# A change to a kernel

A Trainium2 kernel in raw Bass for eight cores. Each change is traced through the code before it is run; then its result is given, and at the end why.

## The inputs

From the reference program:

~~~python
D_MODEL = 1024
BATCH = 1
SEQ = 16384
DEPTH = 1
HEAD_DIM = 64
ATTN_GROUPS = ((128, 1), (512, 4), (2048, 16))
HEADS_PER_GROUP = 4
N_ATTN_HEADS = HEADS_PER_GROUP * len(ATTN_GROUPS)
ATTN_WIDTH = N_ATTN_HEADS * HEAD_DIM
ATTN_OUT_WIDTH = HEADS_PER_GROUP * HEAD_DIM
POOL_WINDOWS = (2, 4, 8, 16)
POOL_GROUP_WIDTH = D_MODEL // 16
POOL_WIDTH = POOL_GROUP_WIDTH * len(POOL_WINDOWS)
N_BRANCHES = 2
IN_WIDTH = 3 * ATTN_WIDTH + POOL_WIDTH + N_BRANCHES * D_MODEL
FFN_HIDDEN = -(-8 * D_MODEL // (3 * 256)) * 256
ROPE_THETA = 10000.0
EPS = 1e-6
NEG_INF = -1e30
kernel_name = "hybrid_dilated_attn_pool_gated_swiglu"
def setup_inputs(seed: int = 0) -> dict:
    key = jax.random.key(seed)
    ks = jax.random.split(key, 13)
    f32 = jnp.float32
    def w(k, shape, fan_in):
        return jax.random.normal(k, shape, f32) * (fan_in ** -0.5)
    def gain(k, n):
        return 1.0 + 0.1 * jax.random.normal(k, (DEPTH, n), f32)
    return {
        "x": jax.random.normal(ks[0], (BATCH, SEQ, D_MODEL), f32),
        "g_pre_mix": gain(ks[1], D_MODEL),
        "w_in": w(ks[2], (DEPTH, D_MODEL, IN_WIDTH), D_MODEL),
        "w_pool_mix": w(ks[3], (DEPTH, len(POOL_WINDOWS), POOL_GROUP_WIDTH, POOL_GROUP_WIDTH), POOL_GROUP_WIDTH),
        "pool_scale": gain(ks[4], POOL_WIDTH),
        "w_proj_attn": w(ks[5], (DEPTH, ATTN_OUT_WIDTH, D_MODEL), ATTN_OUT_WIDTH),
        "w_proj_pool": w(ks[6], (DEPTH, POOL_WIDTH, D_MODEL), POOL_WIDTH),
        "w_out": w(ks[7], (DEPTH, D_MODEL, D_MODEL), D_MODEL),
        "g_post_mix": gain(ks[8], D_MODEL),
        "g_pre_ffn": gain(ks[9], D_MODEL),
        "w_gate_up": w(ks[10], (DEPTH, D_MODEL, 2 * FFN_HIDDEN), D_MODEL),
        "w_down": w(ks[11], (DEPTH, FFN_HIDDEN, D_MODEL), FFN_HIDDEN),
        "g_post_ffn": gain(ks[12], D_MODEL),
    }
~~~

## The kernel

This version passes the check below. Parts that the changes do not touch are left out, as marked.

~~~python
import numpy as np
import concourse.bass as bass
import concourse.mybir as mybir
from concourse.bass_utils import run_bass_kernel_spmd
F32 = mybir.dt.float32
BF16 = mybir.dt.bfloat16
AF = mybir.ActivationFunctionType
ALU = mybir.AluOpType
NCORES = 8
S = 16384
D = 1024
T = S // NCORES
NT = T // 128
HT = 2048
FF = 2816
NJ = FF // 128
EPS = 1e-6
KB = 1024
# ... lines 19 to 24 left out
class Eng:
# ... lines 26 to 32 left out
    def wait(self, *evs):
        for ev in evs:
            if ev is None:
                continue
            if isinstance(ev, (list, tuple)):
                self.wait(*ev)
                continue
            key = id(ev.sem)
            if self.seen.get(key, 0) >= ev.val:
                continue
            self.seen[key] = ev.val
            sem, val = ev.sem, ev.val
            self.meta.append(("wait", id(sem), val))
            self.ops.append(lambda e, sem=sem, val=val: e.wait_ge(sem, val))
    def op(self, fn, waits=(), signal=True):
        self.wait(*waits)
        if signal:
            self.count += 1
            sem, val = self.sem, self.count
            self.meta.append(("inc", id(sem), 1))
            self.ops.append(lambda e, fn=fn, sem=sem: fn(e).then_inc(sem, 1))
            return Ev(sem, val)
        self.ops.append(lambda e, fn=fn: fn(e))
        return None
    def last(self):
        return Ev(self.sem, self.count) if self.count else None
    def dma(self, out, in_, dsem, waits=(), **kw):
        self.wait(*waits)
        dsem.count += 16
        sem = dsem.sem
        self.meta.append(("inc", id(sem), 16))
        self.ops.append(lambda e, out=out, in_=in_, sem=sem, kw=kw: e.dma_start(out=out, in_=in_, **kw).then_inc(sem, 16))
        return Ev(sem, dsem.count)
# ... lines 66 to 69 left out
class Prog:
# ... lines 71 to 76 left out
        self.sp = Eng("sync")
# ... lines 78 to 88 left out
    def dsem(self, name):
        return DSem(self.new_sem(name))
    def sb(self, name, shape, dtype, off):
        esz = 2 if dtype == BF16 else 4
        n = 1
        for s_ in shape[1:]:
            n *= s_
        assert off % 32 == 0, (name, off)
        assert off + n * esz <= ARENA_BYTES, (name, off, n * esz)
        self.nsb += 1
        return self.nc.alloc_sbuf_tensor_at("%s_%d" % (name, self.nsb), list(shape), dtype, offset=ARENA_BASE + off)
    def barrier(self):
        evs = [e.last() for e in self.cengs]
        for e in self.engs:
            e.wait(*evs)
    def check_deadlock(self):
# ... lines 105 to 107 left out
        while progress:
            progress = False
            for e in self.engs:
                while pos[e.name] < len(e.meta):
                    kind, sid, val = e.meta[pos[e.name]]
                    if kind == "wait":
                        if semv.get(sid, 0) >= val:
# ... lines 115 to 118 left out
                    else:
                        semv[sid] = semv.get(sid, 0) + val
# ... lines 121 to 125 left out
    def run(self):
        self.check_deadlock()
        nc = self.nc
        with nc.Block() as block:
# ... lines 130 to 138 left out
            def _(e):
# ... lines 140 to 142 left out
            def _(e):
# ... lines 144 to 146 left out
            def _(e):
# ... lines 148 to 151 left out
ARENA_BASE = 18432
ARENA_BYTES = 229376 - ARENA_BASE
class Ring:
    def __init__(self, items):
        self.items = list(items)
        self.free = [None] * len(self.items)
        self.i = 0
    def get(self):
        k = self.i % len(self.items)
        self.i += 1
        return k, self.items[k], self.free[k]
    def release(self, k, ev):
        self.free[k] = ev
def build_program(taps=(), stop_after=None):
    nc = bass.Bass("TRN2", target_bir_lowering=False)
    def din(name, shape, dt=F32):
        return nc.dram_tensor(name, list(shape), dt, kind="ExternalInput").ap()
    xh = din("xh", [HT, D])
    xo = din("xo", [T, D])
    wq_d = din("wq", [6, 128, 8, 128])
    wk_d = din("wk", [6, 128, 8, 128])
    wv_d = din("wv", [3, 128, 8, 256])
    wu_d = din("wu", [2, 128, 8, 128])
    wg_d = din("wg", [8, 128, 2, 8, 128])
    wmix_d = din("wmix", [4, 64, 64])
    wpa_d = din("wpa", [128, 2, D])
    sel_d = din("sel", [64, 2, 128])
    wpp_d = din("wpp", [128, 2, D])
    wout_d = din("wout", [128, 8, D])
    wgu_d = din("wgu", [NJ, 128, 2, 8, 128])
    wdn_d = din("wdn", [128, NJ, D])
    gpre_d = din("gpre", [128, 8])
    gffn_d = din("gffn", [128, 8])
    gpost_d = din("gpost", [128, D])
    gfin_d = din("gfin", [128, D])
# ... lines 187 to 194 stand in the diff
    out_d = nc.dram_tensor("out", [T, D], F32, kind="ExternalOutput").ap()
    x1s_d = nc.dram_tensor("x1s", [T, D], F32, kind="Internal").ap()
    tap_d = {}
    for name, shape, dt in taps:
        tap_d[name] = nc.dram_tensor("tap_" + name, list(shape), dt, kind="ExternalOutput").ap()
    P = Prog(nc)
    pe, act, dve, pool, sp = P.pe, P.act, P.dve, P.pool, P.sp
    d_tap = P.dsem("d_tap")
    def tap(name, ap):
        if name not in tap_d:
            return
        P.barrier()
        nd = len(tap_d[name].shape)
        idx = tuple(slice(None) for _ in range(nd))
        evt = sp.dma(tap_d[name][idx], ap, d_tap)
        for e_ in P.engs:
            e_.wait(evt)
    def finish():
        P.barrier()
# ... lines 214 to 216 left out
    pscm = nc.psum_tensor("ps", [128, 8, 512], F32)
    ps = pscm.__enter__()
    bank_free = [None] * 8
# ... lines 220 to 225 left out
    ident = P.sb("ident", [128, 128], BF16, take(256))
    rotm = P.sb("rotm", [128, 128], BF16, take(256))
    masks = P.sb("masks", [128, 4, 512], BF16, take(4096))
    gpre = P.sb("gpre", [128, 8], F32, take(32))
# ... lines 230 to 233 left out
    uh = P.sb("uh", [128, 2, 16], F32, take(128))
    ssA = P.sb("ssA", [128, 48], F32, take(192))
    msA = P.sb("msA", [128, 48], F32, take(192))
    rsA = P.sb("rsA", [128, 48], F32, take(192))
    nhalf = P.sb("nhalf", [128, 1], F32, take(64))
    onesf = P.sb("onesf", [128, 64], F32, take(256))
    wmixb = P.sb("wmixb", [128, 2, 128], BF16, take(512))
    assert o <= 6 * KB + 512, o
    o = 7 * KB
    R_HT = take(32 * KB)
    R_K = take(35328)
    R_Q = take(24 * KB)
    R_V = take(69 * 4 * 66 * 2)
    R_W = take(24 * KB)
    R_WS = take(8 * KB)
    R_ST = take(17 * KB)
# ... lines 250 to 256 stand in the diff
          P.sb("kT2", [128, 2, 4096], BF16, R_K + 8704 + 10240)]
    KOFF = [1920, 1536, 0]
    qT = P.sb("qT", [128, 6, 2048], BF16, R_Q)
    vA = P.sb("vA", [128, 69, 4, 66], BF16, R_V)
    d_c = P.dsem("d_const")
    act.dma(gpre[:, :], gpre_d[:, :], d_c)
    act.dma(gffn[:, :], gffn_d[:, :], d_c)
    act.dma(pscale[:, :], pscale_d[:, :], d_c)
    act.dma(invw[:, :], invw_d[:, :], d_c)
    ev_const = act.dma(invc[:, :, :], invc_d[:, :, :], d_c)
    ev_ms1 = dve.op(lambda e: e.memset(nhalf[:, :], -0.5))
    ev_ms2 = dve.op(lambda e: e.memset(onesf[:, :], 1.0))
    ev_ms3 = dve.op(lambda e: e.memset(vA[:, 48:69, :, 64:66], 1.0))
    ev_ms4 = dve.op(lambda e: e.memset(wmixb[:, :, :], 0.0))
    pool.wait(ev_ms1)
    dve.wait(ev_const)
# ... lines 273 to 316 stand in the diff
        if rstd_mode["act"]:
            e1 = act.op(lambda e: e.activation(out=msA[:, col:col + 1], in_=ssA[:, col:col + 1], func=AF.Sqrt, scale=1.0 / D, bias=EPS), waits=[ev_ss])
            return dve.op(lambda e: e.reciprocal(out=rsA[:, col:col + 1], in_=msA[:, col:col + 1]), waits=[e1])
        e1 = pool.op(lambda e: e.tensor_scalar(out=msA[:, col:col + 1], in0=ssA[:, col:col + 1], scalar1=1.0 / D, scalar2=EPS,
# ... lines 321 to 331 stand in the diff
        jl = junks if jl is None else jl
        st = junk_st if st is None else st
        k = st["i"] % 2
        st["i"] += 1
        ev = act.op(lambda e: e.activation(out=jl[k][:, :], in_=in_ap, func=AF.Square, accum_out=ssA[:, col:col + 1]),
# ... lines 337 to 405 stand in the diff
        pe.wait(fr, bank_free[bank], *extra_waits)
        ev = None
        for k in range(8):
            ev = pe.op(lambda e, k=k: e.matmul(ps[:, bank, 0:n], lhsT=wfn(k), rhs=rhsfn(k), start=(k == 0), stop=(k == 7)),
# ... lines 410 to 495 stand in the diff
        pe.wait(fr, bank_free[bank], *extra_waits)
        ev = None
        for k in range(8):
            ev = pe.op(lambda e, k=k: e.matmul(ps[:, bank, 0:256], lhsT=tok_ap_fn(k), rhs=wv_tile[:, g, k, :], start=(k == 0), stop=(k == 7)),
                       signal=(k == 7))
        src = ps[:, bank, 0:256].rearrange("p (h d) -> p h d", h=4)
        vflip[0] += 1
        if evac == "act" or (evac is None and vflip[0] % 2):
            ev2 = act.op(lambda e: e.activation(out=vA[:, blk, :, 0:64], in_=src, func=AF.Copy), waits=[ev])
        else:
            ev2 = dve.op(lambda e: e.tensor_copy(out=vA[:, blk, :, 0:64], in_=src), waits=[ev])
        pj_ring.release(k_, ev2)
        bank_free[bank] = ev2
        return ev2
    def blk_idx(g, s_, m):
        if g == 0:
            return 48 if m == 0 else m - 1
# ... lines 513 to 591 stand in the diff
        ev_uhc.append(dve.op(lambda e, c=c: e.tensor_copy(out=X[:, c, 0:16], in_=uh[:, c, :])))
        for b in range(4):
            k_, bank, ev = proj_fm(lambda k, c=c: wu_t[c][:, k, :], lambda k, b=b: hT[:, k, b * 512:(b + 1) * 512], 512)
            ev2 = act.op(lambda e, c=c, b=b, bank=bank: e.activation(out=X[:, c, 16 + b * 512:16 + (b + 1) * 512], in_=ps[:, bank, 0:512], func=AF.Copy),
                         waits=[ev])
            pj_ring.release(k_, ev2)
            bank_free[bank] = ev2
    ev_X = act.last()
# ... lines 600 to 603 left out
    L = 2064
    pev = [ev_X] + ev_uhc
    engs2 = [dve, pool]
    for c in range(2):
        eng = engs2[c]
        e1 = eng.op(lambda e, c=c: e.tensor_tensor(out=Y[:, 1:L], in0=X[:, c, 1:L], in1=X[:, c, 0:L - 1], op=ALU.add), waits=pev)
        if c == 0:
            e2 = eng.op(lambda e: e.tensor_tensor(out=Z[64:128, 3:L], in0=Y[64:128, 3:L], in1=Y[64:128, 1:L - 2], op=ALU.add), waits=[e1])
            fin = [(0, 64, Y), (64, 128, Z)]
            elast = e2
        else:
            e2 = eng.op(lambda e: e.tensor_tensor(out=Z[:, 3:L], in0=Y[:, 3:L], in1=Y[:, 1:L - 2], op=ALU.add), waits=[e1])
            e3 = eng.op(lambda e: e.tensor_tensor(out=Y[:, 7:L], in0=Z[:, 7:L], in1=Z[:, 3:L - 4], op=ALU.add), waits=[e2])
            e4 = eng.op(lambda e: e.tensor_tensor(out=Z[64:128, 15:L], in0=Y[64:128, 15:L], in1=Y[64:128, 7:L - 8], op=ALU.add), waits=[e3])
# ... lines 618 to 631 left out
        v_block(wvr, 0, lambda k, n=n: hT[:, k, n * 128:(n + 1) * 128], blk_idx(0, 0, 1 + n), evac="act")
    for rho in range(4):
        for n1 in range(4):
            v_block(wvr, 1, lambda k, rho=rho, n1=n1: hT[:, k, 512 * n1 + rho:512 * (n1 + 1):4], blk_idx(1, rho, 1 + n1), evac="act")
    for r in range(16):
        v_block(wvr, 2, lambda k, r=r: hT[:, k, r:2048:16], blk_idx(2, r, 1), evac="act")
    ev_z = pev
    for c in range(2):
# ... lines 640 to 646 stand in the diff
            bank_free[bank] = ev2
    P.barrier()
    acc = P.sb("acc", [128, 4, 2048], F32, R_W)
    PTc = [P.sb("PTc%d" % i, [128, 512], BF16, R_ST + i * KB) for i in range(3)]
    PTp = [P.sb("PTp%d" % i, [128, 512], BF16, R_ST + 4 * KB + i * KB) for i in range(3)]
    pt_free = [None, None, None]
    s_ring = Ring([(0, 1), (2, 3), (4, 5)])
    o_ring = Ring([6, 7])
# ... lines 655 to 663 left out
    def kcols(g, s_, slot, prev):
# ... lines 665 to 672 left out
        m = 0 if prev else 1
        return slice(r * 256 + 128 * m, r * 256 + 128 * (m + 1)), blk_idx(2, r, m)
    def acc_dst(g, s_, h):
        if g == 0:
            return acc[0:65, h, s_ * 512:(s_ + 1) * 512], None
        if g == 1:
            return acc[0:65, h, s_:2048:4], None
        a3 = acc[0:65, h, :].rearrange("p (a r) -> p r a", r=16)[:, 4 * s_:4 * s_ + 4, :]
# ... lines 681 to 687 stand in the diff
        pe.wait(frO, bank_free[bankO], ev_mc, ev_mp)
        ev = None
        for slot in range(4):
            _, bp = kcols(g, s_, slot, True)
            _, bc = kcols(g, s_, slot, False)
            pe.op(lambda e, slot=slot, bp=bp: e.matmul(ps[0:65, bankO, slot * 128:(slot + 1) * 128], lhsT=vA[:, bp, h, 0:65],
                                                       rhs=PTp[ub][:, slot * 128:(slot + 1) * 128], start=True, stop=False), signal=False)
            ev = pe.op(lambda e, slot=slot, bc=bc: e.matmul(ps[0:65, bankO, slot * 128:(slot + 1) * 128], lhsT=vA[:, bc, h, 0:65],
                                                            rhs=PTc[ub][:, slot * 128:(slot + 1) * 128], start=False, stop=True), signal=(slot == 3))
        pt_free[ub] = ev
        dst, rr = acc_dst(g, s_, h)
        src = ps[0:65, bankO, :]
        if rr is not None:
            src = src.rearrange(rr, r=4)
        if g == 0:
            ev2 = act.op(lambda e: e.activation(out=dst, in_=src, func=AF.Copy), waits=[ev])
            acc_g0_ev[0] = ev2
        else:
            ev2 = dve.op(lambda e: e.tensor_tensor(out=dst, in0=src, in1=dst, op=ALU.add), waits=[ev, acc_g0_ev[0]])
        o_ring.release(ko, ev2)
        bank_free[bankO] = ev2
        return ev2
    att_u = 0
    for g in range(3):
        for s_ in range(4):
            for h in range(4):
                ub = att_u % 3
                att_u += 1
                pr, hf = h // 2, h % 2
                p0 = 64 * hf
                ks, (bC, bP), frS = s_ring.get()
                pe.wait(frS, bank_free[bC], bank_free[bP])
                evs = None
                for slot in range(4):
                    qs = qcols(g, s_, slot)
                    kc, _ = kcols(g, s_, slot, False)
                    kp, _ = kcols(g, s_, slot, True)
# ... lines 725 to 728 left out
                ev_ec = act.op(lambda e, ub=ub, bC=bC: e.activation(out=PTc[ub][:, :], in_=ps[:, bC, :], func=AF.Exp, scale=0.125),
                               waits=[evs, pt_free[ub]])
# ... lines 731 to 735 left out
                ev_mc = dve.op(lambda e, ub=ub: e.tensor_tensor(out=PTc[ub][:, :], in0=PTc[ub][:, :], in1=masks[:, MC, :], op=ALU.mult), waits=[ev_ec])
                ev_mp = dve.op(lambda e, ub=ub, mp=mp: e.tensor_tensor(out=PTp[ub][:, :], in0=PTp[ub][:, :], in1=masks[:, mp, :], op=ALU.mult), waits=[ev_ep])
# ... lines 738 to 742 left out
    P.barrier()
# ... lines 744 to 758 left out
    d_wm2 = P.dsem("d_wm2")
# ... lines 760 to 762 left out
    d_wg = [P.dsem("d_wg%d" % i) for i in range(2)]
# ... lines 764 to 777 left out
    def norm_rows(h):
        hb = h % 2
        ev_ln = act.op(lambda e: e.activation(out=lnrow1[64:65, :], in_=acc[64:65, h, :], func=AF.Ln), waits=[ex_prev[0]])
        ev_ex = act.op(lambda e: e.activation(out=rrow[h][64:65, :], in_=lnrow1[64:65, :], func=AF.Exp, scale=-1.0), waits=[ev_ln])
# ... lines 782 to 786 left out
    def norm_apply(h):
# ... lines 788 to 790 left out
        for b in range(4):
            k_, bank, fr = pj_ring.get()
            pe.op(lambda e, b=b, bank=bank: e.matmul(ps[0:64, bank, 0:512], lhsT=onesb[64:65, 0:64], rhs=hirow[hb][64:65, b * 512:(b + 1) * 512],
                                                     start=True, stop=False), waits=[fr, bank_free[bank], ev_hi, ev_lo, ev_ob], signal=False)
            ev = pe.op(lambda e, b=b, bank=bank: e.matmul(ps[0:64, bank, 0:512], lhsT=onesb[64:65, 0:64], rhs=lorow[hb][64:65, b * 512:(b + 1) * 512],
                                                          start=False, stop=True))
            ev2 = dve.op(lambda e, b=b, bank=bank: e.tensor_tensor(out=oT[0:64, h, b * 512:(b + 1) * 512], in0=ps[0:64, bank, 0:512],
                                                                   in1=acc[0:64, h, b * 512:(b + 1) * 512], op=ALU.mult), waits=[ev])
# ... lines 799 to 888 left out
    xin = [P.sb("xin%d" % i, [128, D], F32, R_ST + i * 4 * KB) for i in range(4)]
# ... lines 890 to 911 left out
        ev = None
        for hf in range(2):
# ... lines 914 to 917 left out
    def norm_part(pr_, ev_mm, col, gvec, ev_g, b):
        yap = pair_ap(pr_)
        ev_sq = sq_accum(yap, col, [ev_mm], junks2, junk_st2)
        ev_rs = rstd_chain(ev_sq, col)
        ev_t = dve.op(lambda e: e.scalar_tensor_tensor(out=tb[b][:, :], in0=yap, scalar=rsA[:, col:col + 1], in1=gvec[:, :], op0=ALU.mult, op1=ALU.mult),
# ... lines 923 to 925 left out
        ev_o = pool.op(lambda e: e.tensor_tensor(out=outbuf[:, :], in0=tb[b][:, :], in1=xres[:, :], op=ALU.add), waits=[ev_t, ev_xres, out_free])
# ... lines 927 to 930 left out
        ev_o = add_part(ev_t, xres, ev_xres, outbuf, out_free, b)
# ... lines 932 to 934 left out
        col = ss_col[0] % 48
# ... lines 936 to 938 left out
        bank_free[pr_[0]] = ev_t
        bank_free[pr_[1]] = ev_t
# ... lines 941 to 943 left out
        xb = i % 3
        ev_o = add_part(ev_t, xin[b], ev_x, x1b[xb], x1b_free[xb], i % 3)
# ... lines 946 to 950 left out
        (i, b, ev_o, ev_st) = st
        col2 = ss_col[0] % 48
        ss_col[0] += 1
        ev_sq = sq_accum(x1b[b][:, :], col2, [ev_o], junks2, junk_st2)
        ev_rs = rstd_chain(ev_sq, col2)
        return (i, b, ev_st, col2, ev_rs)
    def wout_stage2b2(st):
        (i, b, ev_st, col2, ev_rs) = st
        b2 = i % 2
        ev_xs = act.op(lambda e: e.activation(out=xs2[b2][:, :], in_=x1b[b][:, :], func=AF.Copy, scale=rsA[:, col2:col2 + 1]), waits=[ev_rs, xs2_free[b2]])
        x1b_free[b] = [ev_xs, ev_st]
        k_, bank, fr = tr_ring2.get()
        psb = ps[:, bank, :].bitcast(BF16).rearrange("p (k t) -> p k t", k=8)
        pe.wait(ev_xs, fr, bank_free[bank])
        ev_tr = None
# ... lines 966 to 968 left out
        ev_ev = dve.op(lambda e: e.tensor_tensor(out=hT[:, :, i * 128:(i + 1) * 128], in0=psb, in1=gffn[:, :].unsqueeze(2).to_broadcast([128, 8, 128]), op=ALU.mult),
                       waits=[ev_tr])
        tr_ring2.release(k_, ev_ev)
        bank_free[bank] = ev_ev
    wgu_boot = [P.sb("wgub%d" % i, [128, 2, 8, 128], BF16, R_Q + i * 4 * KB) for i in range(2)]
    d_gub = [P.dsem("d_gub%d" % i) for i in range(2)]
    boot_ev = [pool.dma(wgu_boot[i][:, :, :, :], wgu_d[i], d_gub[i]) for i in range(2)]
    d_wd = P.dsem("d_wd")
    ev_gf = sp.dma(gfin[:, :], gfin_d[:, :], P.dsem("d_gfin"))
# ... lines 978 to 989 left out
    P.barrier()
# ... lines 991 to 996 left out
    d_gu = [P.dsem("d_gu%d" % i) for i in range(3)]
    gu_free = [None, None, None]
    sa_free = [None, None]
    d_x1i = [P.dsem("d_x1i%d" % i) for i in range(2)]
    d_out = [P.dsem("d_out%d" % i) for i in range(2)]
# ... lines 1002 to 1011 left out
    def issue_gu(idx):
        hf, j = loads[idx]
        b = idx % 3
        ld_ev[idx] = pool.dma(wgu[b][:, :, :, :], wgu_d[j], d_gu[b], waits=[gu_free[b]])
# ... lines 1016 to 1018 left out
    for hf in range(2):
        for j in range(NJ):
# ... lines 1021 to 1027 left out
            for b in range(2):
# ... lines 1029 to 1032 left out
                pe.wait(fra, bank_free[ba], bank_free[bb], ld_ev[idx])
                for k in range(8):
                    e1 = pe.op(lambda e, k=k, wbuf=wbuf, ba=ba, tok=tok: e.matmul(ps[:, ba, :], lhsT=wbuf[:, 0, k, :], rhs=hT[:, k, tok], start=(k == 0), stop=(k == 7)),
                               signal=(k == 7))
                for k in range(8):
                    e2 = pe.op(lambda e, k=k, wbuf=wbuf, bb=bb, tok=tok: e.matmul(ps[:, bb, :], lhsT=wbuf[:, 1, k, :], rhs=hT[:, k, tok], start=(k == 0), stop=(k == 7)),
                               signal=(k == 7))
                if b == 1:
                    gu_free[wb] = e2
                es = act.op(lambda e, ub=ub, ba=ba: e.activation(out=sa[ub][:, :], in_=ps[:, ba, :], func=AF.Silu), waits=[e1, sa_free[ub]])
# ... lines 1043 to 1049 left out
        for il in range(8):
            i = hf * 8 + il
            b = i % 2
            ev_x1 = sp.dma(xin[b][:, :], x1s_d[i * 128:(i + 1) * 128, :], d_x1i[b], waits=[xin_free[b], x1_store_ev[i]])
            kp, pr_, frp = pair_ring2.get()
            pe.wait(frp, bank_free[pr_[0]], bank_free[pr_[1]], ev_wd, ev_ff)
            ev = None
            for h2 in range(2):
                for j in range(NJ):
                    ev = pe.op(lambda e, j=j, h2=h2, pr_=pr_, il=il: e.matmul(ps[:, pr_[0] + h2, :], lhsT=ffT[:, j, il * 128:(il + 1) * 128],
                                                                               rhs=wdn[:, j, h2 * 512:(h2 + 1) * 512], start=(j == 0), stop=(j == NJ - 1)),
                               signal=(j == NJ - 1 and h2 == 1))
            col = ss_col[0] % 48
            ss_col[0] += 1
            ev_t, ev_o = norm_res(pr_, ev, col, gfin, ev_gf, xin[b], ev_x1, obuf[b], obuf_free[b], b)
# ... lines 1065 to 1068 left out
            ev_out = sp.dma(out_d[i * 128:(i + 1) * 128, :], obuf[b][:, :], d_out[b], waits=[ev_o])
            obuf_free[b] = ev_out
            out_evs.append(ev_out)
        dve.wait(pe.last())
    sp.wait(out_evs[-1], out_evs[-2])
    for e_ in P.cengs:
        e_.wait(out_evs[-1], out_evs[-2])
    P.run()
    pscm.__exit__(None, None, None)
    return nc
def _rope_tables():
    half = 32
    inv_freq = 10000.0 ** (-(np.arange(half, dtype=np.float64) * 2.0 / 64.0))
    pos = np.arange(-HT, S, dtype=np.float64)
    ang = pos[:, None] * inv_freq[None, :]
    cos = np.cos(ang).astype(np.float32)
    sin = np.sin(ang).astype(np.float32)
# ... lines 1086 to 1094 stand in the diff
    f = np.float32
    x = np.asarray(x, f).reshape(S, D)
    w_in = np.asarray(w_in, f)[0]
    def chunks(wcols, n):
        nc_ = wcols.shape[1] // n
        return np.ascontiguousarray(wcols.reshape(8, 128, nc_, n).transpose(2, 1, 0, 3))
    wq = chunks(w_in[:, 0:768], 128)
    wk = chunks(w_in[:, 768:1536], 128)
    wv = chunks(w_in[:, 1536:2304], 256)
    wu = chunks(w_in[:, 2304:2560], 128)
# ... lines 1105 to 1107 left out
    wmix = np.ascontiguousarray(np.asarray(w_pool_mix, f)[0])
# ... lines 1109 to 1121 left out
    gpre = fm(g_pre_mix[0])
# ... lines 1123 to 1129 left out
    C, Sn = _rope_tables()
    ident = np.eye(128, dtype=f)
    rotm = np.zeros((128, 128), f)
# ... lines 1133 to 1139 left out
    common = dict(wq=wq, wk=wk, wv=wv, wu=wu, wg=wg, wmix=wmix, wpa=wpa, sel=sel, wpp=wpp, wout=wout, wgu=wgu, wdn=wdn,
                  gpre=gpre, gffn=gffn, gpost=gpost, gfin=gfin, pscale=pscale, invw=invw, ident=ident, rotm=rotm)
    in_maps = []
    for c in range(NCORES):
        mH = mP if c > 0 else np.zeros_like(mP)
        masks = np.zeros((128, 4, 512), f)
        masks[:, 0] = np.tile(mC, (1, 4))
        masks[:, 1] = np.tile(mP, (1, 4))
        masks[:, 2] = np.tile(mH, (1, 4))
        masks[:, 3] = np.concatenate([mH, mP, mP, mP], axis=1)
        xo = x[c * T:(c + 1) * T]
        xh_ = x[c * T - HT:c * T] if c > 0 else np.zeros((HT, D), f)
        tpos = np.arange(16, dtype=f) + c * T
        cnt = np.minimum(tpos[None, :] + 1.0, wpart[:, None])
# ... lines 1154 to 1160 stand in the diff
           g_post_mix, g_pre_ffn, w_gate_up, w_down, g_post_ffn):
    in_maps = _host_inputs(x, g_pre_mix, w_in, w_pool_mix, pool_scale, w_proj_attn, w_proj_pool, w_out,
                           g_post_mix, g_pre_ffn, w_gate_up, w_down, g_post_ffn)
    nc = build_program()
    res = run_bass_kernel_spmd(nc, in_maps, core_ids=list(range(NCORES)))
    out = np.concatenate([np.asarray(r["out"], np.float32) for r in res.results], axis=0)
    return out.reshape(1, S, D)
~~~

## The check

Each version is built for the chip and then run in the instruction-level simulator with its race detector on. The run must end, and the outputs must be finite and agree with the reference within bounds. A version can fail by a data race, a semaphore race, a deadlock, NaN or inf, wrong values, a read of memory that it has not written, or a refusal by the build. The simulator fills memory that was never written with NaN and refuses most reads of bytes that still belong to an earlier tile.

## Change 1, to the kernel above

~~~diff
--- before.py
+++ after.py
@@ -187,8 +187,8 @@
     pscale_d = din("pscale", [128, 2])
     invw_d = din("invw", [128, 2])
     invc_d = din("invc", [128, 2, 16])
-    cos_d = din("cost", [128, HT + T])
-    sin_d = din("sint", [128, HT + T])
+    cos_d = din("cost", [3, 128, HT + T])
+    sin_d = din("sint", [3, 128, HT + T])
     ident_d = din("ident", [128, 128])
     rotm_d = din("rotm", [128, 128])
     masks_d = din("masks", [128, 4, 512])
@@ -250,7 +250,8 @@
     R_ZT = take(8 * KB)
     R_YP = take(8 * KB)
     R_PT = take(4 * KB)
-    assert o <= ARENA_BYTES, o
+    R_END = o
+    assert o + 2 * KB <= ARENA_BYTES, o
     hT = P.sb("hT", [128, 8, 2048], BF16, R_HT)
     kT = [P.sb("kT0", [128, 2, 2176], BF16, R_K),
           P.sb("kT1", [128, 2, 2560], BF16, R_K + 8704),
@@ -273,44 +274,22 @@
     wqk = P.sb("wqk", [128, 12, 8, 128], BF16, R_W)
     wvr = P.sb("wvr", [128, 3, 8, 256], BF16, R_YP)
     wu_t = [P.sb("wu%d" % i, [128, 8, 128], BF16, R_WS + i * 2 * KB) for i in range(2)]
-    pq = []
-    pq_sem = {}
-    pq_ev = {}
-    pq_left = {}
-    def pq_add(group, out, in_, waits=()):
-        if group not in pq_sem:
-            pq_sem[group] = P.dsem("d_pq_" + group)
-            pq_left[group] = 0
-        pq_left[group] += 1
-        pq.append((group, out, in_, waits))
-    def pq_issue(n=1):
-        for _ in range(n):
-            if not pq:
-                return
-            group, out, in_, waits = pq.pop(0)
-            pq_ev[group] = pool.dma(out, in_, pq_sem[group], waits=list(waits))
-            pq_left[group] -= 1
-    def pq_need(group):
-        while pq_left[group] > 0:
-            pq_issue(1)
-        return pq_ev[group]
-    pq_add("ident", ident[:, :], ident_d[:, :])
-    pq_add("rotm", rotm[:, :], rotm_d[:, :])
-    for c in (10, 11):
-        pq_add("wk2", wqk[:, c, :, :], wk_d[c - 6])
-    for g in range(3):
-        pq_add("wv", wvr[:, g, :, :], wv_d[g])
-    for c in (8, 9, 6, 7):
-        pq_add("wk%d" % ((c - 6) // 2), wqk[:, c, :, :], wk_d[c - 6])
-    for c in range(2):
-        pq_add("wu", wu_t[c][:, :, :], wu_d[c])
-    for c in range(6):
-        pq_add("wq", wqk[:, c, :, :], wq_d[c])
-    pq_add("masks", masks[:, :, :], masks_d[:, :, :])
-    for g in range(4):
-        c, hf = g // 2, g % 2
-        pq_add("wmix", wmixb[64 * hf:64 * hf + 64, c, 64 * hf:64 * hf + 64], wmix_d[g, :, :], waits=[ev_ms4])
-    pe.wait(pq_need("ident"))
+    wld_ev = {}
+    wld_sem = {}
+    def wload(group, out, in_, waits=()):
+        if group not in wld_sem:
+            wld_sem[group] = P.dsem("d_w_" + group)
+        wld_ev[group] = pool.dma(out, in_, wld_sem[group], waits=list(waits))
+    def load_wk(g):
+        for c in (6 + 2 * g, 7 + 2 * g):
+            wload("wk%d" % g, wqk[:, c, :, :], wk_d[c - 6])
+    def load_wv(g):
+        wload("wv%d" % g, wvr[:, g, :, :], wv_d[g])
+    def load_wq(g):
+        for c in (2 * g, 2 * g + 1):
+            wload("wq%d" % g, wqk[:, c, :, :], wq_d[c])
+    wload("ident", ident[:, :], ident_d[:, :])
+    pe.wait(wld_ev["ident"])
     ss_col = [0]
     rstd_mode = {"act": False}
     def rstd_chain(ev_ss, col):
@@ -321,11 +300,11 @@
                                                op0=ALU.mult, op1=ALU.add), waits=[ev_ss])
         e2 = pool.op(lambda e: e.tensor_tensor(out=rsA[:, col:col + 1], in0=msA[:, col:col + 1], in1=nhalf[:, :], op=ALU.pow), waits=[e1])
         return e2
-    NXB = 4
-    NXB_MAX = 10
-    xst = [P.sb("xst%d" % i, [128, D], F32, (R_ST + i * 4 * KB) if i < 2 else (R_ZT + (i - 2) * 4 * KB)) for i in range(NXB)]
-    xst += [P.sb("xst%d" % (4 + i), [128, D], F32, R_HT + i * 4 * KB) for i in range(NXB_MAX - NXB)]
+    NXB = 10
+    xst = [P.sb("xst%d" % i, [128, D], F32, (R_ST + i * 4 * KB) if i < 2 else (R_ZT + (i - 2) * 4 * KB)) for i in range(4)]
+    xst += [P.sb("xst%d" % (4 + i), [128, D], F32, R_HT + i * 4 * KB) for i in range(NXB - 4)]
     xsb = [P.sb("xsb%d" % i, [128, D], BF16, R_ST + 8 * KB + i * 2 * KB) for i in range(2)]
+    xsb.append(P.sb("xsb2", [128, D], BF16, R_END))
     junks = [P.sb("junk%d" % i, [128, D], BF16, R_ST + 12 * KB + i * 2 * KB) for i in range(2)]
     junk_st = {"i": 0, "ev": [None, None]}
     def sq_accum(in_ap, col, waits, jl=None, st=None):
@@ -337,69 +316,47 @@
                     waits=list(waits) + [st["ev"][k]])
         st["ev"][k] = ev
         return ev
-    d_x = [P.dsem("d_x%d" % i) for i in range(NXB_MAX)]
-    xst_free = [None] * NXB_MAX
-    pa_nxb = [NXB]
-    xsb_free = [None, None]
+    d_x = [P.dsem("d_x%d" % i) for i in range(NXB)]
+    xst_free = [None] * NXB
+    xsb_free = [None, None, None]
     tr_ring = Ring([0, 1])
-    pa_state = {"q": [], "n": 0, "lag": 1}
-    def pa_stage2(pd):
-        (xin, xb, col, ev_rs, gvec, dst, dst_col, b2, n) = pd
-        if n % 2 == 0 or pa_state.get("all_act"):
-            ev_xs = act.op(lambda e: e.activation(out=xsb[b2][:, :], in_=xin[:, :], func=AF.Copy, scale=rsA[:, col:col + 1]),
-                           waits=[ev_rs, xsb_free[b2]])
+    hTh = P.sb("hTh", [128, 8, 2048], BF16, R_Q)
+    NTH = HT // 128
+    xld, xnorm, hev = {}, {}, {}
+    def x_buf(i):
+        return i % NXB if i < NTH else (i - NTH) % 4
+    def x_load(i):
+        xb = x_buf(i)
+        src = xh[i * 128:(i + 1) * 128, :] if i < NTH else xo[(i - NTH) * 128:(i - NTH + 1) * 128, :]
+        xld[i] = sp.dma(xst[xb][:, :], src, d_x[xb], waits=[xst_free[xb]])
+    def x_sq(i):
+        col = ss_col[0] % 48
+        ss_col[0] += 1
+        ev_sq = sq_accum(xst[x_buf(i)][:, :], col, [xld[i]])
+        xnorm[i] = (col, rstd_chain(ev_sq, col))
+    def x_tr(i, on_act):
+        xb, b3 = x_buf(i), i % 3
+        col, ev_rs = xnorm[i]
+        if on_act:
+            ev_xs = act.op(lambda e: e.activation(out=xsb[b3][:, :], in_=xst[xb][:, :], func=AF.Copy, scale=rsA[:, col:col + 1]),
+                           waits=[ev_rs, xsb_free[b3]])
         else:
-            ev_xs = dve.op(lambda e: e.tensor_scalar(out=xsb[b2][:, :], in0=xin[:, :], scalar1=rsA[:, col:col + 1], scalar2=None, op0=ALU.mult),
-                           waits=[ev_rs, xsb_free[b2]])
+            ev_xs = dve.op(lambda e: e.tensor_scalar(out=xsb[b3][:, :], in0=xst[xb][:, :], scalar1=rsA[:, col:col + 1], scalar2=None, op0=ALU.mult),
+                           waits=[ev_rs, xsb_free[b3]])
         xst_free[xb] = ev_xs
         k_, bank, fr = tr_ring.get()
         psb = ps[:, bank, :].bitcast(BF16).rearrange("p (k t) -> p k t", k=8)
-        pe.wait(ev_xs, fr, bank_free[bank])
-        ev_tr = None
+        pe.wait(ev_xs, fr)
         for k in range(8):
-            ev_tr = pe.op(lambda e, k=k: e.transpose(out=psb[:, k, :], in_=xsb[b2][:, k * 128:(k + 1) * 128], identity=ident[:, :]),
+            ev_tr = pe.op(lambda e, k=k: e.transpose(out=psb[:, k, :], in_=xsb[b3][:, k * 128:(k + 1) * 128], identity=ident[:, :]),
                           signal=(k == 7))
-        xsb_free[b2] = ev_tr
-        ev_ev = dve.op(lambda e: e.tensor_tensor(out=dst[:, :, dst_col:dst_col + 128], in0=psb,
-                                                 in1=gvec[:, :].unsqueeze(2).to_broadcast([128, 8, 128]), op=ALU.mult), waits=[ev_tr])
+        xsb_free[b3] = ev_tr
+        dst, c0 = (hTh, i * 128) if i < NTH else (hT, (i - NTH) * 128)
+        ev_ev = dve.op(lambda e: e.tensor_tensor(out=dst[:, :, c0:c0 + 128], in0=psb,
+                                                 in1=gpre[:, :].unsqueeze(2).to_broadcast([128, 8, 128]), op=ALU.mult), waits=[ev_tr])
         tr_ring.release(k_, ev_ev)
         bank_free[bank] = ev_ev
-        return ev_ev
-    def pa_issue_load(src_rows, idx):
-        xb = idx % pa_nxb[0]
-        return sp.dma(xst[xb][:, :], src_rows, d_x[xb], waits=[xst_free[xb]])
-    def norm_transpose_tile(ev_ld, gvec, dst, dst_col, idx):
-        xb = idx % pa_nxb[0]
-        xin = xst[xb]
-        col = ss_col[0] % 48
-        ss_col[0] += 1
-        ev_sq = sq_accum(xin[:, :], col, [ev_ld])
-        ev_rs = rstd_chain(ev_sq, col)
-        n = pa_state["n"]
-        pa_state["n"] += 1
-        pa_state["q"].append((xin, xb, col, ev_rs, gvec, dst, dst_col, n % 2, n))
-        while len(pa_state["q"]) > pa_state["lag"]:
-            pa_stage2(pa_state["q"].pop(0))
-    def pa_flush():
-        while pa_state["q"]:
-            pa_stage2(pa_state["q"].pop(0))
-    def phase_a(src, ntiles, gvec, dst, between=None, pq_from=0, nxb=NXB, lag=1):
-        pa_nxb[0] = nxb
-        pa_state["lag"] = lag
-        NXB = nxb
-        lds = {}
-        for i in range(min(NXB - lag, ntiles)):
-            lds[i] = pa_issue_load(src[i * 128:(i + 1) * 128, :], i)
-        for i in range(ntiles):
-            if i >= pq_from:
-                pq_issue(2 if len(pq) > 12 else 1)
-            norm_transpose_tile(lds[i], gvec, dst, i * 128, i)
-            j = i + NXB - lag
-            if j < ntiles:
-                lds[j] = pa_issue_load(src[j * 128:(j + 1) * 128, :], j)
-            if between is not None:
-                between(i)
-        pa_flush()
+        hev[i] = ev_ev
     pj_ring = Ring([2, 3, 4, 5, 6, 7])
     def proj_fm(wfn, rhsfn, n, extra_waits=()):
         k_, bank, fr = pj_ring.get()
@@ -410,86 +367,74 @@
                        signal=(k == 7))
         return k_, bank, ev
     RS = R_V + 8 * KB
-    cs = [[P.sb("cos%d" % i, [128, 512], F32, RS + 0 * KB + i * 2 * KB), P.sb("sin%d" % i, [128, 512], F32, RS + 4 * KB + i * 2 * KB)]
-          for i in range(2)]
+    CS_OFF = [RS, RS + 4 * KB, R_V, R_V + 4 * KB]
+    cs = [[P.sb("cos%d" % i, [128, 512], F32, CS_OFF[i]), P.sb("sin%d" % i, [128, 512], F32, CS_OFF[i] + 2 * KB)] for i in range(4)]
     qb_t = [P.sb("qb%d" % i, [128, 512], BF16, RS + 8 * KB + i * KB) for i in range(2)]
     t1_t = [P.sb("t1_%d" % i, [128, 512], F32, RS + 10 * KB + i * 2 * KB) for i in range(2)]
     assert RS + 14 * KB <= R_V + 25344
     t2_t = [P.sb("t2b_%d" % i, [128, 512], F32, R_WS + 4 * KB + i * 2 * KB) for i in range(2)]
-    d_cs = [P.dsem("d_cs%d" % i) for i in range(2)]
-    cs_free = [None, None]
-    cs_i = [0]
-    def load_tables(col0, n=512):
-        b = cs_i[0] % 2
-        cs_i[0] += 1
-        sp.dma(cs[b][0][:, 0:n], cos_d[:, col0:col0 + n], d_cs[b], waits=[cs_free[b]])
-        ev = sp.dma(cs[b][1][:, 0:n], sin_d[:, col0:col0 + n], d_cs[b])
-        return b, ev
+    d_cs = [P.dsem("d_cs%d" % i) for i in range(4)]
+    cs_free = [None] * 4
+    cs_left = [0] * 4
+    def load_tables(b, g, col0, n=512, waits=()):
+        assert cs_left[b] == 0
+        cs_left[b] = 4 if col0 >= HT else 2
+        sp.dma(cs[b][0][:, 0:n], cos_d[g, :, col0:col0 + n], d_cs[b], waits=[cs_free[b], *waits])
+        return b, sp.dma(cs[b][1][:, 0:n], sin_d[g, :, col0:col0 + n], d_cs[b])
+    DIL = (1, 4, 16)
+    def streams(ap, g):
+        r = DIL[g]
+        return ap if r == 1 else ap.rearrange("p (j r) -> p r j", r=r)
+    def by_stream(ap, g):
+        r = DIL[g]
+        return ap if r == 1 else ap.rearrange("p (r j) -> p r j", r=r)
     def q_dst(c, b):
         g = c // 2
-        if g == 0:
-            return qT[:, c, b * 512:(b + 1) * 512]
-        if g == 1:
-            return (qT[:, c, :].rearrange("p (r L) -> p r L", r=4)[:, :, b * 128:(b + 1) * 128], 4)
-        return (qT[:, c, :].rearrange("p (r L) -> p r L", r=16)[:, :, b * 32:(b + 1) * 32], 16)
+        n = 512 // DIL[g]
+        return by_stream(qT[:, c, :], g)[..., b * n:(b + 1) * n]
     def k_dst(g, pr, e0, n):
-        if g == 0:
-            return kT[0][:, pr, e0 - KOFF[0]:e0 - KOFF[0] + n]
-        if g == 1:
-            j0 = (e0 - KOFF[1]) // 4
-            return (kT[1][:, pr, :].rearrange("p (r L) -> p r L", r=4)[:, :, j0:j0 + n // 4], 4)
-        a0 = e0 // 16
-        return (kT[2][:, pr, :].rearrange("p (r L) -> p r L", r=16)[:, :, a0:a0 + n // 16], 16)
+        j0, m = (e0 - KOFF[g]) // DIL[g], n // DIL[g]
+        return by_stream(kT[g][:, pr, :], g)[..., j0:j0 + m]
     rope_state = {"pending": None, "u": 0, "qb_free": [None, None], "t1_free": [None, None], "t2_free": [None, None]}
     def rope_finish(pd):
-        (ub, n, bankA, kA, evA, ev_qb, csb, ev_cs, dst, users) = pd
+        (ub, n, g, bankA, kA, evA, ev_qb, csb, ev_cs, dst) = pd
         kB, bankB, frB = pj_ring.get()
         ev_rot = pe.op(lambda e: e.matmul(ps[:, bankB, 0:n], lhsT=rotm[:, :], rhs=qb_t[ub][:, 0:n], start=True, stop=True),
-                       waits=[ev_qb, frB, bank_free[bankB]])
+                       waits=[ev_qb, frB, bank_free[bankB], wld_ev["rotm"]])
         rope_state["qb_free"][ub] = ev_rot
         ev_t1 = dve.op(lambda e: e.tensor_tensor(out=t1_t[ub][:, 0:n], in0=ps[:, bankA, 0:n], in1=cs[csb][0][:, 0:n], op=ALU.mult),
-                       waits=[evA, ev_cs, rope_state["t1_free"][ub]])
+                       waits=[evA, ev_qb, ev_cs, rope_state["t1_free"][ub]])
         ev_t2 = dve.op(lambda e: e.tensor_tensor(out=t2_t[ub][:, 0:n], in0=ps[:, bankB, 0:n], in1=cs[csb][1][:, 0:n], op=ALU.mult),
                        waits=[ev_rot, rope_state["t2_free"][ub]])
         pj_ring.release(kA, ev_t1)
         bank_free[bankA] = ev_t1
         pj_ring.release(kB, ev_t2)
         bank_free[bankB] = ev_t2
-        if isinstance(dst, tuple):
-            dst_ap, rr = dst
-            i0 = t1_t[ub][:, 0:n].rearrange("p (j r) -> p r j", r=rr)
-            i1 = t2_t[ub][:, 0:n].rearrange("p (j r) -> p r j", r=rr)
-            ev_o = pool.op(lambda e: e.tensor_tensor(out=dst_ap, in0=i0, in1=i1, op=ALU.add), waits=[ev_t1, ev_t2])
-        else:
-            ev_o = pool.op(lambda e: e.tensor_tensor(out=dst, in0=t1_t[ub][:, 0:n], in1=t2_t[ub][:, 0:n], op=ALU.add), waits=[ev_t1, ev_t2])
+        cs_free[csb] = ev_t2
+        cs_left[csb] -= 1
+        ev_o = pool.op(lambda e: e.tensor_tensor(out=dst, in0=by_stream(t1_t[ub][:, 0:n], g), in1=by_stream(t2_t[ub][:, 0:n], g), op=ALU.add),
+                       waits=[ev_t1, ev_t2])
         rope_state["t1_free"][ub] = ev_o
         rope_state["t2_free"][ub] = ev_o
-        users.append(ev_t2)
-        return ev_o
-    def rope_unit(wfn, rhsfn, n, csb, ev_cs, dst, users, extra_waits=()):
+        rope_state["out"] = ev_o
+    def rope_unit(chunk, src, n, g, tab, dst, waits):
         u = rope_state["u"]
         rope_state["u"] += 1
         ub = u % 2
-        kA, bankA, evA = proj_fm(wfn, rhsfn, n, extra_waits)
-        if rope_state.get("qb_dve"):
-            ev_qb = dve.op(lambda e: e.tensor_copy(out=qb_t[ub][:, 0:n], in_=ps[:, bankA, 0:n]), waits=[evA, rope_state["qb_free"][ub]])
-        else:
-            ev_qb = act.op(lambda e: e.activation(out=qb_t[ub][:, 0:n], in_=ps[:, bankA, 0:n], func=AF.Copy),
-                           waits=[evA, rope_state["qb_free"][ub]])
-        prev = rope_state["pending"]
-        rope_state["pending"] = (ub, n, bankA, kA, [evA, ev_qb], ev_qb, csb, ev_cs, dst, users)
-        if prev is not None:
-            return rope_finish(prev)
-        return None
+        k_, bank, fr = pj_ring.get()
+        pe.wait(fr, bank_free[bank], *waits)
+        for k in range(8):
+            ev = pe.op(lambda e, k=k: e.matmul(by_stream(ps[:, bank, 0:n], g), lhsT=wqk[:, chunk, k, :], rhs=streams(src[:, k, :], g),
+                                               start=(k == 0), stop=(k == 7)), signal=(k == 7))
+        ev_qb = act.op(lambda e: e.activation(out=qb_t[ub][:, 0:n], in_=ps[:, bank, 0:n], func=AF.Copy),
+                       waits=[ev, rope_state["qb_free"][ub]])
+        rope_flush()
+        rope_state["pending"] = (ub, n, g, bank, k_, ev, ev_qb, tab[0], tab[1], dst)
     def rope_flush():
         prev = rope_state["pending"]
         rope_state["pending"] = None
         if prev is not None:
-            return rope_finish(prev)
-        return None
-    hTh = P.sb("hTh", [128, 8, 2048], BF16, R_Q)
-    phase_a(xh, HT // 128, gpre, hTh, pq_from=9, nxb=NXB_MAX, lag=2)
-    pe.wait(dve.last())
+            rope_finish(prev)
     vflip = [0]
     def v_block(wv_tile, g, tok_ap_fn, blk, extra_waits=(), evac=None):
         k_, bank, fr = pj_ring.get()
@@ -513,79 +458,114 @@
         if g == 1:
             return 49 + s_ if m == 0 else 16 + 4 * s_ + (m - 1)
         return 53 + s_ if m == 0 else 32 + s_
-    users = []
-    items = []
-    blk_state = {}
-    def it_tables(col0, n=512):
-        def f():
-            blk_state["cs"] = load_tables(col0, n)
-        return f
-    def it_rope(wfn, rhsfn, n, dst, ew):
-        def f():
-            csb, ev_cs = blk_state["cs"]
-            rope_unit(wfn, rhsfn, n, csb, ev_cs, dst, users, extra_waits=ew())
-        return f
-    def it_endblk():
-        def f():
+    def k_halo(buf, g, e0, n):
+        tab = load_tables(buf, g, e0, n)
+        return [lambda pr=pr: rope_unit(6 + 2 * g + pr, hTh[:, :, e0:e0 + n], n, g, tab, k_dst(g, pr, e0, n),
+                                        [wld_ev["wk%d" % g], [hev[t] for t in range(e0 // 128, (e0 + n) // 128)]]) for pr in range(2)]
+    def v_halo(g, r, evac):
+        v_block(wvr, g, lambda k: hTh[:, k, KOFF[g] + r:2048:DIL[g]], blk_idx(g, r, 0), extra_waits=[wld_ev["wv%d" % g]], evac=evac)
+    for i in range(4):
+        x_load(i)
+    k2 = [k_halo(0, 2, 0, 512)]
+    for i in range(4, NXB):
+        x_load(i)
+    k2.append(k_halo(1, 2, 512, 512))
+    wplan = {0: lambda: load_wk(2), 1: lambda: wload("rotm", rotm[:, :], rotm_d[:, :]), 4: lambda: load_wv(2),
+             8: lambda: load_wk(1), 10: lambda: load_wv(1), 12: lambda: load_wk(0), 14: lambda: load_wv(0)}
+    for s_ in range(NTH + 2):
+        if s_ < NTH:
+            x_sq(s_)
+            if s_ in wplan:
+                wplan[s_]()
+        i = s_ - 2
+        if i < 0:
+            continue
+        x_tr(i, i % 3 == 0)
+        if i + NXB < NTH:
+            x_load(i + NXB)
+        if i >= 10 and i < 14:
+            x_load(NTH + i - 10)
+        if i > 4 and i % 4 in (1, 2):
+            k2[i // 4 - 1][i % 4 - 1]()
+        if i > 4 and i % 4 == 3:
             rope_flush()
-            cs_free[blk_state["cs"][0]] = users[-1]
-        return f
-    for b in range(4):
-        items.append(it_tables(b * 512))
-        for pr in range(2):
-            items.append(it_rope(lambda k, pr=pr: wqk[:, 10 + pr, k, :], lambda k, b=b: hTh[:, k, b * 512:(b + 1) * 512], 512,
-                                 k_dst(2, pr, b * 512, 512), lambda: [pq_need("wk2"), pq_need("rotm")]))
-        if b == 3:
-            for pr in range(2):
-                items.append(it_rope(lambda k, pr=pr: wqk[:, 8 + pr, k, :], lambda k: hTh[:, k, 1536:2048], 512,
-                                     k_dst(1, pr, 1536, 512), lambda: [pq_need("wk1")]))
-        items.append(it_endblk())
-    items.append(it_tables(1920, 128))
-    for pr in range(2):
-        items.append(it_rope(lambda k, pr=pr: wqk[:, 6 + pr, k, :], lambda k: hTh[:, k, 1920:2048], 128, kT[0][:, pr, 0:128], lambda: [pq_need("wk0")]))
-    items.append(it_endblk())
-    items.append(lambda: v_block(wvr, 0, lambda k: hTh[:, k, 1920:2048], blk_idx(0, 0, 0), extra_waits=[pq_need("wv")], evac="dve"))
-    for rho in range(4):
-        items.append(lambda rho=rho: v_block(wvr, 1, lambda k, rho=rho: hTh[:, k, 1536 + rho:2048:4], blk_idx(1, rho, 0), extra_waits=[pq_need("wv")], evac="dve"))
+            if i < 15:
+                k2.append(k_halo(i // 4 % 2 ^ 1, 2, (i // 4 + 1) * 512, 512))
+    k1 = k_halo(0, 1, 1536, 512)
+    for f in k2[3]:
+        f()
+    rope_flush()
+    k0 = k_halo(1, 0, 1920, 128)
+    for c in range(2):
+        wload("wu", wu_t[c][:, :, :], wu_d[c])
+    for g in (2, 1, 0):
+        load_wq(g)
+    wload("masks", masks[:, :, :], masks_d[:, :, :])
+    for g in range(4):
+        c, hf = g // 2, g % 2
+        wload("wmix", wmixb[64 * hf:64 * hf + 64, c, 64 * hf:64 * hf + 64], wmix_d[g, :, :], waits=[ev_ms4])
+    rstd_mode["act"] = True
+    own = NTH
+    def it_u(c):
+        k_, bank, fr = pj_ring.get()
+        pe.wait(fr, bank_free[bank], wld_ev["wu"])
+        for k in range(8):
+            ev = pe.op(lambda e, k=k: e.matmul(ps[:, bank, 0:16], lhsT=wu_t[c][:, k, :], rhs=hTh[:, k, 2032:2048], start=(k == 0), stop=(k == 7)), signal=(k == 7))
+        ev2 = dve.op(lambda e: e.tensor_copy(out=uh[:, c, :], in_=ps[:, bank, 0:16]), waits=[ev])
+        pj_ring.release(k_, ev2)
+        bank_free[bank] = ev2
+    own_next = [0]
+    def own_tile():
+        i = own + own_next[0]
+        if own_next[0] < NT:
+            x_sq(i)
+        if 1 <= own_next[0] <= NT:
+            x_tr(i - 1, True)
+            if own_next[0] + 3 < NT:
+                x_load(i + 3)
+        own_next[0] += 1
     for r in range(16):
-        items.append(lambda r=r: v_block(wvr, 2, lambda k, r=r: hTh[:, k, r:2048:16], blk_idx(2, r, 0), extra_waits=[pq_need("wv")], evac="dve"))
-    def it_u(c):
-        def f():
-            k_, bank, ev = proj_fm(lambda k, c=c: wu_t[c][:, k, :], lambda k: hTh[:, k, 2032:2048], 16, extra_waits=[pq_need("wu")])
-            ev2 = dve.op(lambda e, c=c, bank=bank: e.tensor_copy(out=uh[:, c, :], in_=ps[:, bank, 0:16]), waits=[ev])
-            pj_ring.release(k_, ev2)
-            bank_free[bank] = ev2
-        return f
+        v_halo(2, r, "dve" if r % 2 else "act")
+        if r % 4 == 3:
+            own_tile()
+    for f in k1:
+        f()
+    own_tile()
+    for r in range(4):
+        v_halo(1, r, "dve")
+    k0[0]()
+    q_order = [(b, g) for b in range(4) for g in (2, 1, 0)]
+    tabs = {}
+    def own_tables(q, waits=()):
+        if q < len(q_order):
+            b, g = q_order[q]
+            tabs[q] = load_tables(q % 4, g, HT + b * 512, 512, waits)
+    own_tables(0)
+    k0[1]()
+    own_tile()
+    rope_flush()
+    own_tables(1)
+    v_halo(0, 0, "dve")
     for c in range(2):
-        items.append(it_u(c))
-    def between(i):
-        for _ in range(3):
-            if items:
-                items.pop(0)()
-    pa_state["all_act"] = True
-    rope_state["qb_dve"] = True
-    rstd_mode["act"] = True
-    phase_a(xo, NT, gpre, hT, between=between)
-    while items:
-        items.pop(0)()
-    pa_state["all_act"] = False
-    rope_state["qb_dve"] = False
+        it_u(c)
+    ev_hTh = pe.last()
+    pool.wait(ev_hTh)
+    nu = 0
+    for q, (b, g) in enumerate(q_order):
+        for c in (6 + 2 * g, 7 + 2 * g, 2 * g, 2 * g + 1):
+            dst = q_dst(c, b) if c < 6 else k_dst(g, c % 2, HT + b * 512, 512)
+            rope_unit(c, hT[:, :, b * 512:(b + 1) * 512], 512, g, tabs[q], dst,
+                      [wld_ev["wk%d" % g], wld_ev["wq%d" % g], [hev[own + 4 * b + t] for t in range(4)]])
+            if c == 6 + 2 * g:
+                own_tables(q + 2, [ev_hTh])
+            if nu % 12 in (1, 4, 6, 9):
+                own_tile()
+            nu += 1
+    rope_flush()
     rstd_mode["act"] = False
-    P.barrier()
-    users = []
-    for b in range(4):
-        csb, ev_cs = load_tables(HT + b * 512)
-        for c in range(12):
-            if c < 6:
-                dst = q_dst(c, b)
-            else:
-                dst = k_dst((c - 6) // 2, (c - 6) % 2, HT + b * 512, 512)
-            rope_unit(lambda k, c=c: wqk[:, c, k, :], lambda k, b=b: hT[:, k, b * 512:(b + 1) * 512], 512, csb, ev_cs, dst, users,
-                      extra_waits=[pq_need("wq")])
-        rope_flush()
-        cs_free[csb] = users[-1]
-    P.barrier()
+    dve.wait(rope_state["out"], pe.last())
     ev_ones = dve.op(lambda e: e.memset(vA[:, 0:48, :, 64:66], 1.0))
+    act.wait(ev_ones)
     X = P.sb("X", [128, 2, 2064], F32, R_W)
     ev_uhc = []
     for c in range(2):
@@ -640,7 +620,7 @@
         for b in range(4):
             k_, bank, fr = pj_ring.get()
             ev = pe.op(lambda e, c=c, b=b, bank=bank: e.matmul(ps[:, bank, 0:512], lhsT=wmixb[:, c, :], rhs=zT[:, c, b * 512:(b + 1) * 512], start=True, stop=True),
-                       waits=[fr, bank_free[bank], pq_need("wmix")] + ev_z)
+                       waits=[fr, bank_free[bank], wld_ev["wmix"]] + ev_z)
             ev2 = act.op(lambda e, c=c, b=b, bank=bank: e.activation(out=ypool[:, c, b * 512:(b + 1) * 512], in_=ps[:, bank, 0:512], func=AF.Copy,
                                                                       scale=pscale[:, c:c + 1]), waits=[ev])
             pj_ring.release(k_, ev2)
@@ -681,7 +661,7 @@
         return a3, "p (r a) -> p r a"
     att_q = []
     acc_g0_ev = [None]
-    dve.wait(pq_need("masks"))
+    dve.wait(wld_ev["masks"])
     def att_finish(pd):
         (g, s_, h, ub, ev_mc, ev_mp) = pd
         ko, bankO, frO = o_ring.get()
@@ -1086,9 +1066,13 @@
     d = np.arange(128) % 64
     i = d % 32
     sgn = np.where(d < 32, -1.0, 1.0).astype(np.float32)
-    C = np.ascontiguousarray(cos[:, i].T)
-    Sn = np.ascontiguousarray((sin[:, i] * sgn[None, :]).T)
-    return C, Sn
+    C = cos[:, i].T
+    Sn = (sin[:, i] * sgn[None, :]).T
+    by = [np.arange(512).reshape(512 // r, r).T.reshape(-1) for r in (1, 4, 16)]
+    def stacked(t):
+        t = t.reshape(128, -1, 512)
+        return np.stack([t[:, :, o].reshape(128, -1) for o in by])
+    return stacked(C), stacked(Sn)
 _PROG_CACHE = {}
 def _host_inputs(x, g_pre_mix, w_in, w_pool_mix, pool_scale, w_proj_attn, w_proj_pool, w_out,
                  g_post_mix, g_pre_ffn, w_gate_up, w_down, g_post_ffn):
@@ -1154,7 +1138,7 @@
         invc = np.ascontiguousarray((1.0 / cnt).astype(f).reshape(2, 128, 16).transpose(1, 0, 2))
         m = dict(common)
         m.update(xh=np.ascontiguousarray(xh_), xo=np.ascontiguousarray(xo), masks=masks, invc=invc,
-                 cost=np.ascontiguousarray(C[:, c * T:c * T + HT + T]), sint=np.ascontiguousarray(Sn[:, c * T:c * T + HT + T]))
+                 cost=np.ascontiguousarray(C[:, :, c * T:c * T + HT + T]), sint=np.ascontiguousarray(Sn[:, :, c * T:c * T + HT + T]))
         in_maps.append(m)
     return in_maps
 def kernel(x, g_pre_mix, w_in, w_pool_mix, pool_scale, w_proj_attn, w_proj_pool, w_out,
~~~

### Trace

1. Hunks in order.
- `cos_d`, `sin_d` become [3, 128, HT+T], one table set per dilation.
- `R_END` is added, with `xsb2` (2 KiB) behind the old arena end.
- The `pq_*` queue becomes `wload` with `wld_ev` and semaphores `d_w_*`.
- The xst count is fixed at 10, with three xsb. `phase_a` is replaced by `x_load`, `x_sq`, `x_tr` on banks 0 and 1.
- `cs` has four table pairs; `load_tables` gains a buffer number, `g` and `cs_left`.
- `rope_unit` and `rope_finish` write stream order into PSUM; `q_dst` and `k_dst` are rewritten.
- The halo and own schedules are rewritten, and two barriers disappear.
- `wmix` and `masks` waits are renamed; the host permutes its tables.

2. Space. The base is 7168. Adding 32768, 35328, 24576, 36432, 24576, 8192, 17408, 8192, 8192 and 4096 gives 206928. `xsb2` brings it to 208976. The limit is 229376 - 18432 = 210944. Rounding inside `take` is unseen, but 36432 rounded up to 32 adds only 16 bytes. The space holds.

3. Table order. The host builds `np.arange(512).reshape(512 // r, r).T`, so position (rho, j) holds token j*r + rho of each 512 block. `rhs=streams(...)` reads "p (j r) -> p r j" and the output is contiguous "(r j)". The orders agree. Blocks start at multiples of 512 because c*T and e0 are (0, 512, 1024, 1536, and HT + b*512). The exception is e0=1920, which uses g=0, where the order is the identity.

4. Destinations. For g=1, own b=0: (2048-1536)/4 = 128, width 128, row length 640. For g=2, b=3: (2048+1536)/16 = 224, width 32, row length 256. For g=0 the offset is 128 + b*512. The last ends at 2176, the size of `kT0`. All fit.

5. x buffers. Halo tiles 10..13 use buffers 0..3. At i=10..13, `x_tr(i)` runs first and sets `xst_free[xb]`, then `x_load(NTH + i - 10)` takes the same buffer. Buffers 4..9 lie under `hT`. Their last readers are tile 14 (DVE) and tile 15 (ACT). The first `hT` write is DVE's evacuation of tile 16, which waits for the transpose, which waits for ACT's scale of tile 16, issued after ACT's tile 15. ScalarE's queue is strict FIFO, and the event chain carries ACT's count. Covered.

6. Table buffers. `k2` uses 0, 1, then at i=7 `1 ^ 1 = 0`, and at i=11 `0 ^ 1 = 1`. Each follows a flush, so `cs_left` is 0. `k1` takes 0 after `k2[2]` is flushed at i=15. `k0` takes 1 after the flush of `k2[3]`. `own_tables(0)` needs buffer 0 drained: `k0[0]()` finishes the second `k1` unit first. The asserts pass. Buffers 2 and 3 at `R_V` cover 8 KiB, below block 48 of `vA` at 25344 bytes.

7. Does a pending rope unit keep its PSUM bank? `Ring.get` hands out `self.i % 6` whether or not the slot was released; protection comes only from the event stored by `release`. A pending unit's slot is released only in `rope_finish`: `pj_ring.release(kA, ev_t1)`. So at most five gets may fall between a unit's get and its finish. The schedule needs counting wherever a flush is missing.

8. Halo main loop: units at i%4 = 1 and 2, flush at 3; `x_tr` uses `tr_ring` only. The second unit gets n, the first's finish n+1, and the flush n+2. No wrap. The same holds for `k2[3]`, followed by `rope_flush()`, which leaves `pending` None.

9. Then sixteen `v_halo(2, r)` calls each get and release. Let the first `k1` unit get index a. With nothing pending, its flush does nothing. The second `k1` unit gets a+1, and its flush finishes the first, getting a+2. The second is now pending in slot (a+1) mod 6, unreleased. No `rope_flush()` follows `for f in k1: f()`.

10. `own_tile()` touches banks 0 and 1. `for r in range(4): v_halo(1, r, "dve")` gets a+3, a+4, a+5, a+6. Slot a+6 is slot a, released by the first unit's `ev_t1`, so that one is legal. Then `k0[0]()` runs `k_, bank, fr = pj_ring.get()` with index a+7, equal to a+1 mod 6. It receives the bank of the pending unit.

11. What does the PE wait for there? `pe.wait(fr, bank_free[bank], *waits)`. `fr` and `bank_free[bank]` are still the events of that slot's earlier use, a `v_halo(2, ...)` evacuation, since the pending unit has stored nothing. `waits` are `wld_ev["wk0"]` and the `hev` of tile 15, both older. Nothing names the pending unit's reader, because that instruction has not been appended yet: `ev_t1` is created in the `rope_flush()` lower down in the same `rope_unit` call.

12. The reader: `ev_t1 = dve.op(... in0=ps[:, bankA, 0:n] ..., waits=[evA, ev_qb, ev_cs, ...])`, with n=512, `evA` from the second `k1` unit's own matmuls. It does not wait for the k0 matmuls writing `ps[:, bank, 0:128]`, nor do they wait for it. DVE's newest PE event before it is that of `v_halo(1, 3)`, which precedes the k0 matmuls. Thus PE write and VectorE read of one bank are unordered. The Trainium skill's PSUM page says TensorE and VectorE on one bank and quadrant at once raise a collision, with no hardware arbitration.

13. Could ACT's copy order it? The k0 copy `ev_qb` waits for the k0 matmuls but feeds only k0's own tuple; `t1` of k1 waits for k1's `ev_qb`, which is earlier. No closure. On the likely timing the PE goes first, since k0's matmuls follow `v_halo(1, 3)` directly while DVE still evacuates it; `t1` then reads k0 projections in columns 0..127, spoiling `kT1` halo keys for pair 1.

14. Other places. `k0[1]` is pending over `own_tile()` only, then flushed. In the own loop each unit gets one and its finish one, so the distance is at most 3. `pool.wait(ev_hTh)` guards q writes over `hTh`, and `own_tables(q + 2, [ev_hTh])` guards nothing more dangerous. The final `dve.wait(rope_state["out"], pe.last())` covers the `vA` memset over tables and rope scratch, with `act.wait(ev_ones)` behind it.

15. Weighing. The missing order in steps 9 to 12 follows from the ring arithmetic on every core, independent of schedule. No circular wait arises, since PE waits only for past events. Wrong values would follow from the same overlap, but the race detector should meet the unordered PSUM access first. The forecast is a data race on the bank shared by the second `k1` unit and `k0[0]`.

Verdict before the run: it fails with a data race (chance of passing: 4 in 100).

### Result

The version failed with a data race.

~~~text
PsumBankConflict: PSUM bank conflict (core 0): DVE READ(ps) and the earlier PE WRITE(ps) both use PSUM bank 5, partitions 0-31, and nothing orders them: the earlier instruction is PE instruction #417 and engine DVE is only synchronized with PE instructions through #409.
Prior Instruction I-633 :  PE Matmult out=[dt.float32@ps_set+2560:[[4096, 128], [1, 128]]] in=[dt.bfloat16@hTh_41_83_set+16256:[[16384, 128], [1, 128]], dt.bfloat16@wqk_22_64_set+7040:[[12288, 128], [1, 128]]] start_tensor_calc=False stop_tensor_calc=True tile_size=(128, 128) tile_position=(0, 0)  update:S[p_tensor]++1
Current Instruction I-7526 : DVE TensorTensor out=[dt.float32@t1_1_53_95_set:[[512, 128], [1, 512]]] in=[dt.float32@ps_set+2560:[[4096, 128], [1, 512]], dt.float32@cos0_42_84_set:[[512, 128], [1, 512]]] op=AluOpType.mult  update:S[p_vector]++1
~~~

## Trying a fix

Steps 9 to 12 found it. Bank 5 is the pending second `k1` unit's slot. PE #417 is the last of `k0[0]`'s eight matmuls, #409 the last of `v_halo(1, 3)`, and I-7526 the late `ev_t1`. Flushing right after `k1` stores its release before those gets.

~~~diff
--- before.py
+++ after.py
@@ -531,4 +531,5 @@
     for f in k1:
         f()
+    rope_flush()
     own_tile()
     for r in range(4):
~~~

The flush takes the slot two after the pending unit's and records `ev_t1` on that unit's slot, so any reuse waits for the read. It adds no allocation, and `cs_left[0]` reaches 0 before `own_tables(0)`. Every later pending unit is finished within three gets. The halo and table overlaps have recounted waits. What remains is a second fault hidden in the removed barriers or left-out lines, which seems unlikely. Chance of passing: 86 in 100.

The patched version passed the check.

The pass confirms that finishing the pending `k1` unit before `own_tile()` clears the reported conflict and shows no second fault; the patched version was not run on a chip. It cures the fault. It gives up the deferral of this one finish past `own_tile()`, whose transposes stood between the unit's matmuls and its rotation. A flush between `own_tile()` and the `v_halo(1, r)` loop would by the count keep it; no run tested that.

## Why change 1 failed

The rule is in the code's ring arithmetic: `Ring.get` hands out a slot whether or not it was released, so a slot whose holder has stored no event is open to reuse six gets on. Before the change, `it_endblk` flushed the g=1 halo units before any `v_block` item was run. A chip could be harmed: the PSUM page gives error 1004 and bad data for TensorE and VectorE on one bank and quadrant at once.

The trace in hindsight. Steps 9 to 12 decided it, and the result settles the missing order of step 12.

Step 7 is false: "at most five gets may fall between a unit's get and its finish". The limit is four, because `rope_finish` takes `kB` before releasing `kA`; after five, `kB` itself would be the pending unit's bank. The slip left the finding intact.

Step 14 undersells `own_tables(q + 2, [ev_hTh])`. `hTh` takes 32 KiB from `R_Q`, of which only 24 KiB lie below `R_V`, so table buffers 2 and 3 lie over its last 8 KiB and need that wait.

Step 13's guess that the PE writes first agrees with the message, which lists the PE write as the earlier; the spoiled keys it predicts stay not run. Step 2's sum rests on `take`, whose body is left out; the patched version built with it.

To carry over. When a deferred consumer holds a slot of a ring whose `get` does not check for release, count every `get` from its own to its finish, the finish's own included, at each place where other users of the ring are scheduled in between.
